# A change to a kernel

A Trainium2 kernel in raw Bass. Each change is traced through the code before it is run; then its result is given, and at the end why.

## The inputs

From the reference program:

~~~python
D_MODEL = 1024
BATCH = 1
SEQ = 512
DEPTH = 2
GRID_W = 64
N_HEADS = 16
N_KV_HEADS = 4
HEAD_DIM = D_MODEL // N_HEADS
GROUP = N_HEADS // N_KV_HEADS
Q_BLOCK = 128
ROPE_THETA = 10000.0
ATTN_QKV = N_HEADS * HEAD_DIM + 2 * N_KV_HEADS * HEAD_DIM
GLA_HEADS = 4
GLA_DK = D_MODEL // 2 // GLA_HEADS
GLA_DV = D_MODEL // GLA_HEADS
GLA_QK = GLA_HEADS * GLA_DK
GLA_V = GLA_HEADS * GLA_DV
GATE_RANK = 16
GATE_TAU = 16.0
GLA_CHUNK = 64
GLA_IN = 2 * GLA_QK + 2 * GLA_V + 2 * GATE_RANK
D_FF = 4 * D_MODEL
N_MIXERS = 2
N_ATTN = (DEPTH + 1) // 2
N_GLA = DEPTH // 2
EPS = 1e-6
DEPTH_2 = 1
CHUNK = 64
HEAD_DIM_2 = 64
A_HEADS = 4
A_LEFT_CHUNKS = 8
A_MAX_REL = 128
B_HEADS = 4
C_HEADS = 4
IDX_HEADS = 4
IDX_DIM = 64
TOPK_MAX = 256
N_BRANCH = 3
MIX_W = 256
D_FF_2 = 2816
CONV_W = 3
NEG = -1e30
N_IN = sum(COL_SIZES)
_drawn_inputs = setup_inputs
def setup_inputs(seed=0):
    out = dict(first_inputs(seed))
    for name, value in second_inputs(seed + 1).items():
        if name != "x":
            out[name + "_2"] = value
    return out
def setup_inputs(seed=0):
    import zlib
    import numpy as np
    out = dict(_drawn_inputs(seed))
    spreads = {}
    factors = {'attn_q_norm': 5.477,
     'attn_k_norm': 5.869,
     'b_ada_2': 2.711,
     'b_gate_2': 27.701,
     'rel_table_2': 4.588,
     'conv_b_2': 8.0,
     'gla_b_gate': 2.755}
    for name, (base, spread) in spreads.items():
        noise = np.random.default_rng([zlib.crc32(name.encode()), seed]).standard_normal(out[name].shape)
        drawn = base * np.exp(spread * noise) if base else spread * noise
        out[name] = __import__('jax').numpy.asarray(drawn.astype(out[name].dtype))
    for name, factor in factors.items():
        out[name] = (out[name] * factor).astype(out[name].dtype)
    return out
~~~

## The kernel

This version passes the check below. Parts that the changes do not touch are left out, as marked.

~~~python
from contextlib import ExitStack
import numpy as np
import concourse.bass as bass
import concourse.mybir as mybir
F32 = mybir.dt.float32
F32R = mybir.dt.float32r
ALU = mybir.AluOpType
ACT = mybir.ActivationFunctionType
AX = mybir.AxisListType.X
P = 128
S = 512
D = 1024
KT = D // P
# ... lines 14 to 29 left out
N_QKV, N_PROJ, N_MLP, N_GLA, N_MIX, N_GATE = 6, 4, 2 * MLP_UNITS, 13, 10, 16
N_FFN = 3 * FFN_UNITS
B_QKV = 0
B_WO0 = B_QKV + N_QKV
B_MLP0 = B_WO0 + N_PROJ
B_GLA = B_MLP0 + N_MLP
B_WO1 = B_GLA + N_GLA
B_MLP1 = B_WO1 + N_PROJ
B_MIX = B_MLP1 + N_MLP
B_GATE = B_MIX + N_MIX
B_WOUT = B_GATE + N_GATE
B_FFN = B_WOUT + N_PROJ
# ... lines 42 to 55 left out
def build(nc, xT_d, wb_d, ada_d, prm_d, con_d, rope_d, gup_d, rel_d, sel_d, out_d, upto=99):
    with ExitStack() as ctx:
        def sb(name, shape, dt=F32, scope=ctx):
            return scope.enter_context(nc.sbuf_tensor(name, shape, dt))
        def sem(name):
            return ctx.enter_context(nc.semaphore(name))
        x = sb("x", [P, KT, S])
        h_hi = sb("h_hi", [P, KT, S], F32R)
        h_lo = sb("h_lo", [P, KT, S], F32R)
# ... lines 65 to 71 left out
        gain2 = sb("gain2", [P, 4, KT])
        sq = sb("sq", [P, 2, 1024])
        rstd = sb("rstd", [P, S])
        cact = sb("cact", [P, KT])
        identr = sb("identr", [P, P], F32R)
        ps = ctx.enter_context(nc.psum_tensor("ps", [P, 8, S], F32))
# ... lines 78 to 86 left out
        with ExitStack() as scope:
            at_ = {n: sb(n, s, d, scope) for n, s, d in [
                ("a_kh", [P, 2, S], F32R), ("a_kl", [P, 2, S], F32R), ("a_qh", [P, 8, S], F32R), ("a_ql", [P, 8, S], F32R),
# ... lines 90 to 92 left out
            with ExitStack() as s2:
                at_.update({n: sb(n, s, F32, s2) for n, s in [
                    ("a_sq", [P, 2, 1024]), ("a_g", [P, 2, 1024]), ("a_rs", [P, 1024]), ("a_rot", [P, 1024]),
                    ("a_cos", [P, S]), ("a_sin", [P, S])]})
            with ExitStack() as s2:
                at_.update({n: sb(n, s, F32R, s2) for n, s in [("a_th", [P, 2, TT, S]), ("a_tl", [P, 2, TT, S])]})
# ... lines 99 to 101 left out
        with ExitStack() as scope:
            gl = {n: sb(n, s, F32, scope) for n, s in [
                ("g_q", [P, 2, GLA_H, S]), ("g_k", [P, 2, GLA_H, S]), ("g_v", [P, TT, D]), ("g_r", [P, KT, S]),
# ... lines 105 to 111 left out
        with ExitStack() as scope:
# ... lines 113 to 135 left out
            with ExitStack() as s2:
                mx.update({n: sb(n, s, d, s2) for n, s, d in [
                    ("x_mhi", [P, KT, S], F32R), ("x_mlo", [P, KT, S], F32R), ("x_gate", [P, 3, 1024], F32),
                    ("x_m", [P, 2, 1024], F32)]})
        ff = scoped([
            ("y", [P, KT, S], F32), ("f_hi", [P, 2, 2, S], F32R), ("f_lo", [P, 2, 2, S], F32R),
# ... lines 142 to 148 left out
        block_done = sem("block_done")
# ... lines 150 to 163 left out
        def split_hi(act, b, slot):
            act.wait_ge(w_in[slot], _land(b, slot))
            if not (isinstance(b, int) and b < 2):
                act.wait_ge(block_done, b - 1)
            act.activation(w_hi[:, slot], w_raw[:, slot], ACT.Copy).then_inc(hi_done, 1)
        def _land(b, slot):
            return 16 * (b // 2 + 1) if isinstance(b, int) else (b - slot) * 8 + 16
        def split_lo(dve, b, slot):
            dve.wait_ge(hi_done, b + 1)
            dve.tensor_tensor(w_lo[:, slot], w_raw[:, slot], w_hi[:, slot].bitcast(F32), ALU.subtract).then_inc(split_done, 1)
        def next_hi(act, b, slot):
            if not (isinstance(b, int) and b >= N_BLOCKS):
                split_hi(act, b, slot)
        def next_lo(dve, b, slot):
            if not (isinstance(b, int) and b >= N_BLOCKS):
                split_lo(dve, b, slot)
        def three(pe, out, w, h, start, stop):
            pe.matmul(out, w[0], h[0], start=start, stop=False)
            pe.matmul(out, w[0], h[1], start=False, stop=False)
# ... lines 183 to 197 stand in the diff
                out = ps[:, 2 * pair + t // 2, (t % 2) * 256:(t % 2) * 256 + width]
                for k in range(KT):
                    rows = slice(t * P, (t + 1) * P)
                    w = slice(k * 256, k * 256 + width)
                    pe.matmul(out, h_hi[:, k, rows], w_hi[:, slot, w], start=k == 0, stop=False)
                    pe.matmul(out, h_lo[:, k, rows], w_hi[:, slot, w], start=False, stop=False)
                    last = pe.matmul(out, h_hi[:, k, rows], w_lo[:, slot, w], start=False, stop=k == KT - 1)
            return last.then_inc(block_done, 1) if count else last
        def pair_(i):
            return ps[:, 2 * i:2 * i + 2, :]
        HH = (h_hi, h_lo)
        def squares(n):
            return ff["f_c"] if n == 7 else sq
        def act_square(act, n, j, src):
# ... lines 212 to 218 left out
        def pe_ssq(pe, n, j, bank):
            pe.wait_ge(n_sq, 4 * n + j + 1)
            for i in range(2):
                last = pe.matmul(ps[:, bank, :], ones[:], squares(n)[:, j % 2, i * S:(i + 1) * S],
                                 start=(j == 0 and i == 0), stop=(j == 3 and i == 1))
            last.then_inc(n_ssq, 1)
        def act_std(act, n, bank):
            act.wait_ge(n_ssq, 4 * n + 4)
            alink(act, act.activation(rstd[:], ps[:, bank, :], ACT.Ln, bias=pc("eps"), scale=1.0 / D))
# ... lines 228 to 230 left out
        def act_norm_h(act, n, m, bank, shift=None):
            act_std(act, n, bank)
            for k in range(KT):
                act.wait_ge(n_row, 8 * m + k + 1)
                if shift is None:
                    act.activation(h_hi[:, k, :], trow[:, k % 4], ACT.Copy).then_inc(n_hi, 1)
                else:
                    act.activation(h_hi[:, k, :], trow[:, k % 4], ACT.Identity, bias=shift[:, k:k + 1]).then_inc(n_hi, 1)
        def dve_norm_h(dve, n, m, gain, shift=None):
            dve_rstd(dve, n)
            for k in range(KT + 2):
                if k < KT:
# ... lines 243 to 246 left out
                if k >= 2:
# ... lines 248 to 250 left out
                    hi = h_hi[:, i, :].bitcast(F32)
                    if shift is None:
                        dve.tensor_tensor(h_lo[:, i, :], trow[:, i % 4], hi, ALU.subtract).then_inc(n_app, 1)
                    else:
                        dve.scalar_tensor_tensor(out=h_lo[:, i, :], in0=trow[:, i % 4], scalar=shift[:, i:i + 1], in1=hi,
                                                 op0=ALU.add, op1=ALU.subtract).then_inc(n_app, 1)
        def dve_norm_x(dve, n, gain):
            dve_rstd(dve, n)
            for k in range(KT):
                dve.scalar_tensor_tensor(out=x[:, k, :], in0=x[:, k, :], scalar=gain[:, k:k + 1], in1=rstd[:],
                                         op0=ALU.mult, op1=ALU.mult).then_inc(n_app, 1)
        def dve_norm_add(dve, n, gain):
            dve_rstd(dve, n)
            for k in range(KT + 1):
                if k < KT:
                    if k >= 4:
                        dve.wait_ge(n_app, 8 * n + k - 3)
                    dve.scalar_tensor_tensor(out=trow[:, k % 4], in0=y[:, k, :], scalar=gain[:, k:k + 1], in1=rstd[:],
                                             op0=ALU.mult, op1=ALU.mult).then_inc(y_row, 1)
                if k >= 1:
                    i = k - 1
                    dve.wait_ge(y_row, 8 * ynorms[n] + i + 1)
                    dve.tensor_tensor(x[:, i, :], x[:, i, :], trow[:, i % 4], ALU.add).then_inc(n_app, 1)
# ... lines 274 to 305 stand in the diff
                self.heads, self.causal, self.wide = heads, causal, wide
                self.nmax, self.total, self.rinv, self.ph, self.pl, self.th, self.tl = nmax, total, rinv, ph, pl, th, tl
                self.n = TT * heads
                self.S, self.top, self.exp, self.ri, self.hi, self.lo, self.T, self.th_c, self.tl_c, self.PV, self.oh, self.ol = (
                    sem(name + k) for k in ("_scores", "_max", "_exp", "_rinv", "_p_hi", "_p_lo", "_turned", "_t_hi", "_t_lo", "_pv", "_o_hi", "_o_lo"))
            def part(self, ap, u):
                n = self.tiles(u) * P
                return ap[:, u % 2 * 3 * P:u % 2 * 3 * P + n] if self.causal else ap[:, u % 2, 0:n]
            def tiles(self, u):
                return u % TT + 1 if self.causal else TT
        def pair_block(half, k):
            base, last = (0, 1) if half == 0 else (3 * P, 3)
            return base + 2 * P * k, P if k == last else 2 * P
        def turned_places(A, th, u):
            qt, n = u % TT, A.tiles(u)
# ... lines 321 to 332 left out
        def pe_attend(pe, A, u0, u1, operands, values_of, first, second=None, third=None, fill=None):
            def scores(u):
                head, qt = divmod(u, TT)
                if u == u0:
                    first()
                if u >= 2:
                    pe.wait_ge(A.exp if not A.causal else A.top, u - 1)
                r = slice(64 * (head % 2), 64 * (head % 2) + 64)
                qh, ql, kh, kl = operands(head)
                q, nk = slice(qt * P, (qt + 1) * P), A.tiles(u) * P
                three(pe, ps[:, 6 + u % 2, 0:nk], (qh[r, q], ql[r, q]), (kh[r, 0:nk], kl[r, 0:nk]), True, True).then_inc(A.S, 1)
            def turn(u):
# ... lines 345 to 348 left out
                for src, bank in ((A.ph, 2), (A.pl, 4)):
                    for c in range(A.tiles(u)):
                        w = slice(c * P, (c + 1) * P)
                        last = pe.transpose(ps[:, bank + u % 2, w].bitcast(F32R), A.part(src, u)[:, w], identr[:])
                last.then_inc(A.T, 1)
            def values(u):
                head, c = divmod(u, TT)
                if u == u0 + (0 if A.wide else 1) and third is not None:
                    third()
                if c < 2 and head >= 2:
                    pe.wait_ge(A.ol, head - 1)
# ... lines 360 to 374 left out
            for s in range(u0, u1 + lag):
                if s < u1:
                    scores(s)
                if s == u0 + 1 and second is not None:
# ... lines 379 to 381 left out
                if s == u1 + 2 and fill is not None:
                    fill()
                if u0 <= s - lag < u1 and (A.wide or (s - lag) % 2):
                    values(s - lag)
        def act_attend(act, A, u0, u1, source, dst, beside=None):
            def probs(u):
                act.wait_ge(A.top, u + 1)
                if u >= 3 and not A.causal:
                    act.wait_ge(A.lo, u - 2)
                n = A.tiles(u) * P
                act.activation(p_s[:, u % 3, 0:n], source(u), ACT.Exp, bias=A.nmax[:, u:u + 1],
                               accum_out=A.total[:, u:u + 1]).then_inc(A.exp, 1)
            def hi(u):
                act.wait_ge(A.ri, u + 1)
                if u >= 2:
                    act.wait_ge(A.T, u - 1)
                n = A.tiles(u) * P
                act.activation(A.part(A.ph, u), p_s[:, u % 3, 0:n], ACT.Copy, scale=A.rinv[:, u:u + 1]).then_inc(A.hi, 1)
            def turned(u):
                act.wait_ge(A.T, u + 1)
                wait_turned(act, A, u)
                src = ps[:, 2 + u % 2, :].rearrange("p (c q) -> p c q", q=P)
                for dst_, c, n in turned_places(A, A.th, u):
                    ins = act.activation(dst_, src[:, c:c + n, :], ACT.Copy)
                ins.then_inc(A.th_c, 1)
                if A.causal:
                    src = ps[:, 4 + u % 2, :].rearrange("p (c q) -> p c q", q=P)
                    for dst_, c, n in turned_places(A, A.tl, u):
                        ins = act.activation(dst_, src[:, c:c + n, :], ACT.Copy)
                    ins.then_inc(A.tl_c, 1)
            def out(head):
                r = slice(64 * (head % 2), 64 * (head % 2) + 64)
                act.wait_ge(A.PV, (TT if A.wide else 2) * (head + 1))
                act.activation(dst(head)[0][r], ps[r, head % 2, :], ACT.Copy).then_inc(A.oh, 1)
            lag = 9 if A.wide else 6
            for s in range(u0, u1 + lag):
                if u0 <= s - 4 < u1:
                    turned(s - 4)
                if u0 <= s - 1 < u1:
                    hi(s - 1)
                if s < u1:
                    probs(s)
                if u0 <= s - lag < u1 and (s - lag) % TT == TT - 1:
                    out((s - lag) // TT)
                if beside is not None:
                    beside(s)
        def dve_attend(dve, A, u0, u1, top, dst, beside=None):
            def rinv(u):
                dve.wait_ge(A.exp, u + 1)
                dve.reciprocal(A.rinv[:, u:u + 1], A.total[:, u:u + 1]).then_inc(A.ri, 1)
            def lo(u):
                dve.wait_ge(A.hi, u + 1)
                dve.wait_ge(A.ri, u + 1)
                if u >= 2:
                    dve.wait_ge(A.T, u - 1)
                n = A.tiles(u) * P
                dve.scalar_tensor_tensor(out=A.part(A.pl, u), in0=p_s[:, u % 3, 0:n], scalar=A.rinv[:, u:u + 1],
                                         in1=A.part(A.ph, u).bitcast(F32), op0=ALU.mult, op1=ALU.subtract).then_inc(A.lo, 1)
            def turned(u):
                if A.causal:
                    return
                dve.wait_ge(A.T, u + 1)
                wait_turned(dve, A, u)
                src = ps[:, 4 + u % 2, :].rearrange("p (c q) -> p c q", q=P)
                for dst_, c, n in turned_places(A, A.tl, u):
                    ins = dve.tensor_copy(dst_, src[:, c:c + n, :])
                ins.then_inc(A.tl_c, 1)
            def out(head):
                r = slice(64 * (head % 2), 64 * (head % 2) + 64)
                dve.wait_ge(A.oh, head + 1)
                hi, low = dst(head)
                dve.tensor_tensor(low[r], ps[r, head % 2, :], hi[r].bitcast(F32), ALU.subtract).then_inc(A.ol, 1)
            lag = 9 if A.wide else 6
            for s in range(u0, u1 + lag):
                if u0 <= s - 2 < u1:
                    lo(s - 2)
                if u0 <= s - 4 < u1:
                    turned(s - 4)
                if u0 <= s - 1 < u1:
                    rinv(s - 1)
                if s < u1:
                    top(s)
                if u0 <= s - lag < u1 and (s - lag) % TT == TT - 1:
                    out((s - lag) // TT)
                if beside is not None:
                    beside(s)
        A1 = Attention("a", 16, False, True, at_["a_nmax"], at_["a_sum"], at_["a_rinv"], at_["a_ph"], at_["a_pl"], at_["a_th"], at_["a_tl"])
        a_v_hi, a_v_lo, a_raw, a_aux, a_rs, a_rows, a_qhi, a_ready = map(sem, (
            "a_v_hi", "a_v_lo", "a_raw", "a_aux", "a_rs_s", "a_rows", "a_qhi", "a_ready"))
        V_BLOCK = N_QKV - 1
        two = lambda ap: ap.rearrange("p (a s) -> p a s", a=2)
        def attn_pe(pe):
            def aux(j):
# ... lines 475 to 480 left out
                for i in range(2):
                    pe.matmul(ps[:, 4 + i, :], mat(HALVES), at_["a_sq"][:, a % 2, i * S:(i + 1) * S], start=True, stop=True)
                for i in range(2):
                    last = pe.matmul(ps[:, 6 + i, :], mat(ROT_A), at_["a_g"][:, a % 2, i * S:(i + 1) * S], start=True, stop=True)
                last.then_inc(a_aux, 1)
            for j in range(N_QKV):
                b = B_QKV + j
                if j >= 2:
                    pe.wait_ge(a_raw, j - 1)
                if j == V_BLOCK:
                    pe_token_block(pe, b, b % 2, j % 2)
                else:
                    pe_block(pe, b, b % 2, HH, j % 2, rows=0 if j == 0 else None)
                if j >= 1:
                    aux(j - 1)
# ... lines 496 to 505 stand in the diff
                act.wait_ge(a_aux, a + 1)
                if a >= 1:
                    act.wait_ge(a_rows, a)
                alink(act, act.activation(two(at_["a_rs"][:]), ps[:, 4:6, :], ACT.Ln, bias=pc("eps"), scale=1.0 / HD))
                act.activation(at_["a_rs"][:], at_["a_rs"][:], ACT.Exp, scale=-0.5).then_inc(a_rs, 1)
            def q_hi(j):
                a = j
                act.wait_ge(a_rows, a + 1)
                dst = at_["a_kh"][:] if a == 0 else at_["a_qh"][:, 2 * a - 2:2 * a]
                act.activation(dst, two(at_["a_rot"][:]), ACT.Copy).then_inc(a_qhi, 1)
            for j in range(N_QKV):
                b = B_QKV + j
                act.wait_ge(block_done, b + 1)
                if j == V_BLOCK:
                    act.activation(at_["a_vh"][:], ps[:, 2:4, :].rearrange("p a (b n) -> p (a b) n", n=256), ACT.Copy).then_inc(a_v_hi, 1)
                else:
                    a = j
                    if a >= 2:
                        act.wait_ge(a_aux, a - 1)
                        act.wait_ge(a_ready, a - 1)
# ... lines 526 to 536 stand in the diff
                dve.wait_ge(a_aux, a + 1)
                if a == 0:
                    dve.wait_ge(rope_in, 32)
                if a >= 1:
                    dve.wait_ge(a_qhi, a)
                for i in range(2):
                    g = at_["a_g"][:, a % 2, i * S:(i + 1) * S]
                    dve.tensor_tensor(g, g, at_["a_cos"][:], ALU.mult)
                    ins = dve.tensor_tensor(at_["a_rot"][:, i * S:(i + 1) * S], ps[:, 6 + i, :], at_["a_sin"][:], ALU.mult)
                link(dve, ins)
                link(dve, dve.tensor_tensor(at_["a_rot"][:], at_["a_rot"][:], at_["a_g"][:, a % 2], ALU.add))
                dve.wait_ge(a_rs, a + 1)
                dve.scalar_tensor_tensor(out=at_["a_rot"][:], in0=at_["a_rot"][:], scalar=1.0 if j == 0 else HD ** -0.5,
                                         in1=at_["a_rs"][:], op0=ALU.mult, op1=ALU.mult).then_inc(a_rows, 1)
                dve.wait_ge(a_rows, a + 1)
                dve.wait_ge(a_qhi, a + 1)
                hi = at_["a_kh"][:] if a == 0 else at_["a_qh"][:, 2 * a - 2:2 * a]
                lo = at_["a_kl"][:] if a == 0 else at_["a_ql"][:, 2 * a - 2:2 * a]
                dve.tensor_tensor(lo, two(at_["a_rot"][:]), hi.bitcast(F32), ALU.subtract).then_inc(a_ready, 1)
                dve.wait_ge(a_ready, a + 1)
            for j in range(N_QKV):
                b = B_QKV + j
                if j == V_BLOCK:
# ... lines 560 to 572 stand in the diff
            if not (isinstance(u, int) and u < 2):
                pe.wait_ge(m_relu, c - 1)
            pe_block(pe, b, slot, HH, par, rows=rows)
        def mlp_out(pe, i, u, par, b, slot, after=None):
            c = MLP_UNITS * i + u
            pe.wait_ge(m_lo, c + 1)
            pe.wait_ge(split_done, b + 1)
            for q in range(4):
                if not (isinstance(u, int) and u == 0 and q < 2):
                    pe.wait_ge(m_add, 4 * c + q - 1)
                for k in range(2):
                    for n in range(2):
                        last = three(pe, ps[:, 4 + 2 * (q % 2) + n, :], wtile(slot, k * 1024 + (2 * q + n) * P),
                                     (ml["m_hi"][:, par, k, :], ml["m_lo"][:, par, k, :]), k == 0, k == 1)
                last.then_inc(m_out if q < 3 else block_done, 1)
                if after is not None:
                    after(q)
        def mlp_pe(pe, i, b0, n, after_norm=None):
            mlp_in(pe, i, 0, 0, b0, b0 % 2, rows=8 * (n - 1))
# ... lines 592 to 607 left out
        def mlp_act_in(act, i, u, par, b, slot, more=True):
            c = MLP_UNITS * i + u
            act.wait_ge(block_done, b + 1)
            if not (isinstance(u, int) and i == 0 and u < 2):
                act.wait_ge(m_lo, c - 1)
            act.activation(ml["m_r"][:, par].rearrange("p (a s) -> p a s", a=2), pair_(par), ACT.Relu).then_inc(m_relu, 1)
# ... lines 614 to 618 left out
        def mlp_act(act, i, b0, n):
# ... lines 620 to 631 left out
            next_hi(act, b0 + 2 * u + 3, (b0 + 1) % 2)
        def mlp_dve_add(dve, i, u, q, b):
# ... lines 634 to 636 left out
            else:
                dve.wait_ge(block_done, b + 1)
# ... lines 639 to 641 left out
            dve.tensor_tensor(xd, xd, pair_(2 + q % 2), ALU.add).then_inc(m_add, 1)
        def mlp_dve_in(dve, i, u, par, b, slot, prev=True):
# ... lines 644 to 659 left out
        def mlp_dve(dve, i, b0):
# ... lines 661 to 671 left out
            next_lo(dve, b0 + 2 * u + 3, (b0 + 1) % 2)
        g_ev, g_ev2, g_log, g_xr, g_x2, g_b, g_e1, g_e2, g_qk = map(sem, (
            "g_ev", "g_ev2", "g_logits", "g_x_ready", "g_soft", "g_cum", "g_exp", "g_expn", "g_qk"))
        g_aT, g_ac, g_az, g_am, g_kd, g_kT, g_kc, g_ckv, g_st, g_O, g_sq, g_ss, g_rt, g_oh, g_ol, g_row = map(sem, (
# ... lines 676 to 688 left out
        def gla_pe(pe, b0, rows):
# ... lines 690 to 698 left out
            for j in range(N_GLA):
# ... lines 700 to 706 left out
                else:
                    pe_block(pe, b, b % 2, HH, j % 2, rows=rows if j == 0 else None, ntiles=1 if j == 0 else 2)
# ... lines 709 to 713 left out
            def within(h):
                for d in range(2):
                    e, bank = 2 * h + d, half_of(h) + 2 * d
# ... lines 717 to 719 left out
                    for t in range(TT):
                        w = slice(t * P, (t + 1) * P)
                        last = pe.matmul(ps[:, bank, w], qk("g_k", d)[:, h, w], qk("g_q", d)[:, h, w], start=True, stop=True)
                    last.then_inc(g_aT, 1)
                    pe.wait_ge(g_kd, e + 1)
                    for t in range(TT):
                        w = slice(t * P, (t + 1) * P)
                        last = pe.transpose(ps[:, bank + 1, w], gl["g_kd"][:, d, w], mat(IDENT))
                    last.then_inc(g_kT, 1)
            within(0)
            for h in range(GLA_H):
# ... lines 731 to 742 left out
                bank = half_of(h)
                pe.wait_ge(g_am, 2 * (h + 1))
                pe.wait_ge(g_st, 2 * h + 1)
                for i in range(2):
                    vcol = slice(h * 256 + i * P, h * 256 + (i + 1) * P)
                    for t in range(TT):
                        for d in range(2):
                            pe.matmul(ps[:, bank + i, t * P:(t + 1) * P], gl["g_v"][:, t, vcol], gl["g_a"][:, d, t, :],
                                      start=t == 0 and d == 0, stop=False)
                pe.wait_ge(g_st, 2 * h + 2)
                for i in range(2):
                    for n in range(NCH):
                        todo = [d for d in range(2) if n != (0 if d == 0 else NCH - 1)]
                        for d in todo:
                            last = pe.matmul(ps[:, bank + i, n * CH:(n + 1) * CH], gl["g_s"][:, d, n, i * P:(i + 1) * P],
# ... lines 758 to 762 left out
                for i in range(2):
                    last = pe.matmul(ps[:, bank + 2, :], ones[:], sq[:, 0, i * S:(i + 1) * S], start=i == 0, stop=i == 1)
                last.then_inc(g_ss, 1)
        def gla_act(act, b0):
# ... lines 767 to 784 left out
            for j in range(N_GLA):
                b = b0 + j
                act.wait_ge(block_done, b + 1)
                if j == 0:
                    act.activation(gl["g_z"][:], ps[0:32, 0, :], ACT.Copy).then_inc(g_ev, 1)
                elif j < 5:
                    t, i = ("g_q", 2 * (j - 1)) if j < 3 else ("g_k", 2 * (j - 3))
                    act.activation(gl[t][:, 0, i:i + 2, :], pair_(j % 2), ACT.Copy, scale=GLA_DK ** -0.5 if j < 3 else 1.0).then_inc(g_ev, 1)
                elif j < 9:
                    c = 256 * (j - 5)
                    act.activation(gl["g_v"][:, :, c:c + 256], pair_(j % 2).rearrange("p a (b n) -> p (a b) n", n=256), ACT.Copy).then_inc(g_ev, 1)
                else:
                    i = 2 * (j - 9)
                    act.activation(gl["g_r"][:, i:i + 2, :], pair_(j % 2), ACT.Silu).then_inc(g_ev, 1)
                next_hi(act, b + 2, b % 2)
# ... lines 800 to 815 left out
            for h in range(GLA_H):
# ... lines 817 to 829 left out
                for i in range(2):
                    act.wait_ge(g_row, 2 * h + i + 1)
                    act.activation(h_hi[:, 2 * h + i, :], gl["g_r"][:, 2 * h + i, :], ACT.Copy).then_inc(g_oh, 1)
        def gla_dve(dve, b0):
            def cumulate(d):
# ... lines 835 to 837 left out
                for h in range(GLA_H):
                    ins = dve.tensor_tensor_scan(gl["g_t"][:, h, :], con[:, RESET:RESET + S], gl["g_x"][:, h, :], 0.0, ALU.mult, ALU.add)
# ... lines 840 to 846 left out
                else:
# ... lines 848 to 850 left out
                    dve.tensor_tensor(chunks(gl["g_t"][:]), chunks(gl["g_t"][:]), tot, ALU.add).then_inc(g_b, 1)
# ... lines 852 to 855 left out
            for j in range(N_GLA):
                b = b0 + j
                next_lo(dve, b + 2, b % 2)
# ... lines 859 to 887 left out
            def states(h, d):
                prev = None
                for i, n in enumerate(chunks_of(d)):
# ... lines 891 to 893 left out
                    if prev is None:
                        ins = dve.tensor_copy(gl["g_s"][:, d, to, :], chunk_bank(h, d, n))
                    else:
                        ins = dve.scalar_tensor_tensor(out=gl["g_s"][:, d, to, :], in0=gl["g_s"][:, d, prev, :],
                                                       scalar=gl["g_dec"][:, d, h, n:n + 1], in1=chunk_bank(h, d, n), op0=ALU.mult, op1=ALU.add)
# ... lines 899 to 911 left out
            def gated(h):
# ... lines 913 to 916 left out
                for i in range(2):
# ... lines 918 to 920 left out
                    dve.tensor_tensor(h_lo[:, f, :], gl["g_r"][:, f, :], h_hi[:, f, :].bitcast(F32), ALU.subtract).then_inc(g_ol, 1)
# ... lines 922 to 935 left out
        def gla_pool(pool):
            for h in range(GLA_H):
                for d in range(2):
# ... lines 939 to 941 left out
                    pool.affine_select(out=v, in_=v, compare_op=ALU.is_ge, fill=0.0, base=0, pattern=[[0, TT], [sign, P]],
# ... lines 943 to 945 left out
        def ada_pool(pool, half):
# ... lines 947 to 952 left out
            for j in range(j0, j0 + HALF_ADA):
                pool.wait_ge(ada_in[j % 2], 16 * (j // 2 + 1))
                for k in range(KT):
                    w = ml["ada_w"][:, j % 2, k * 256:(k + 1) * 256]
                    i = KT * j + k
# ... lines 958 to 964 left out
                    else:
                        pool.wait_ge(ada_acc_s, i)
                        ins = pool.tensor_tensor(acc, acc, ml["ada_t"][:, k % 2], ALU.add)
# ... lines 968 to 970 left out
        def ada_pe(pe, half):
            pe.wait_ge(ada_acc_s, KT * HALF_ADA * (half + 1))
# ... lines 973 to 975 left out
        def ada_dve(dve, half):
            dve.wait_ge(ada_sum, half + 1)
            n = 2 * HALF_ADA
            link(dve, dve.tensor_tensor(modT[:, n * half:n * half + n], ps[:, 3, 0:n], pc("b_ada", n * half, n), ALU.add))
            for i, (at, one) in enumerate(((8, 1.0), (16, 0.0))):
                last = dve.scalar_tensor_tensor(out=gain2[:, 2 * half + i, :], in0=modT[:, n * half + at:n * half + at + 8], scalar=one,
                                                in1=pc("norm_g", 8 * (2 * half + i), 8), op0=ALU.add, op1=ALU.mult)
# ... lines 983 to 989 left out
        X_PAIR = {7: 3, 9: 0, 8: 1}
# ... lines 991 to 1007 left out
        def mix_pe(pe, b0):
# ... lines 1009 to 1015 left out
            def blk(j):
                b, pair = b0 + j, X_PAIR.get(j, j % 2)
                if 2 <= j < 5:
                    pe.wait_ge(x_raw, j - 1)
                elif j == 7:
                    pe.wait_ge(X.top, 4 * TT)
                elif j == 9:
                    pe.wait_ge(X.ol, 4)
                elif j >= 5:
                    pe.wait_ge(x_ev, j - 4)
                if j == 3:
                    pe_token_block(pe, b, b % 2, 1, width=136, count=False)
                    for k in range(KT):
                        last = three(pe, ps[:, 6, :], wtile(b % 2, k * 256 + P), (h_hi[:, k, :], h_lo[:, k, :]), k == 0, k == KT - 1)
                    last.then_inc(block_done, 1)
                elif j in (6, 9):
                    pe_token_block(pe, b, b % 2, pair)
                else:
                    pe_block(pe, b, b % 2, HH, pair, rows=40 if j == 0 else None)
# ... lines 1035 to 1057 left out
            pe_attend(pe, X, 0, 4 * TT, x_operands, x_values, first=lambda: pe.wait_ge(x_ev, 3), second=lambda: blk(6),
                      third=lambda: pe.wait_ge(x_ev, 4), fill=lambda: blk(7))
            pe.wait_ge(X.ol, 4)
# ... lines 1061 to 1065 left out
            pe_attend(pe, X, 4 * TT, 12 * TT, x_operands, x_values, first=lambda: pe.wait_ge(x_ev, 6), second=lambda: blk(9),
                      third=lambda: pe.wait_ge(x_ev, 7))
        def mix_act(act, b0):
            def tokens(i, n0, n1):
                return pair_(i).rearrange("p a (b n) -> p (a b) n", n=256)[:, :, n0:n1]
            def take(j):
                b = b0 + j
                act.wait_ge(block_done, b + 1)
                if j < 3:
                    if j >= 1:
                        act.wait_ge(x_rot, j)
                    act.activation(two(mx["x_g"][:]), pair_(X_PAIR.get(j, j % 2)), ACT.Copy).then_inc(x_raw, 1)
# ... lines 1078 to 1087 left out
                else:
                    if j == 4:
                        act.wait_ge(x_ready, 2)
                    act.activation(mx["b_kh" if j in (4, 7) else "b_qh"][:], pair_(X_PAIR.get(j, j % 2)), ACT.Copy).then_inc(x_hi, 1)
                if j not in (6, 9):
                    next_hi(act, b + 2, b % 2)
# ... lines 1094 to 1109 left out
            def beside(u0, j):
                def work(s):
                    if s == u0 + 1:
                        take(j)
                    if s == u0 + 3:
                        next_hi(act, b0 + j + 2, (b0 + j) % 2)
                return work
            source = lambda u: p_s[:, u % 3, 0:X.tiles(u) * P]
            for j in range(6):
                take(j)
            act_attend(act, X, 0, 4 * TT, source, x_dst, beside(0, 6))
            take(7)
            take(8)
            act_attend(act, X, 4 * TT, 12 * TT, source, x_dst, beside(4 * TT, 9))
        def mix_dve(dve, b0):
            def tokens(i, n0, n1):
                return pair_(i).rearrange("p a (b n) -> p (a b) n", n=256)[:, :, n0:n1]
            def rope(a):
# ... lines 1128 to 1138 left out
                dve.tensor_tensor(dst, two(mx["x_rot"][:]), two(mx["x_g"][:]), ALU.add).then_inc(x_rot, 1)
# ... lines 1140 to 1147 left out
            def index_scores():
                for i, (qt, h) in enumerate(SCORES):
# ... lines 1150 to 1155 left out
                    else:
                        dve.scalar_tensor_tensor(out=sc, in0=trow[:, i % 3, 0:n], scalar=w, in1=sc, op0=ALU.mult, op1=ALU.add).then_inc(i_acc, 1)
                    dve.wait_ge(i_acc, i + 1)
                    if h == 3:
                        link(dve, dve.tensor_tensor(sc[:, n - P:n], sc[:, n - P:n], mat(ADMIT), ALU.add))
# ... lines 1161 to 1175 left out
            def top(u):
                head, qt = divmod(u, TT)
                h, n = head % 4, X.tiles(u) * P
# ... lines 1179 to 1182 left out
                scaled = lambda lo, hi, add: dve.scalar_tensor_tensor(out=sc[:, lo:hi], in0=s_[:, lo:hi], scalar=HD ** -0.5, in1=add,
                                                                      op0=ALU.mult, op1=ALU.add)
                if head >= 8:
                    ins = scaled(0, n, mat(ADMIT) if qt == 0 else mask_of(qt))
                elif head < 4:
                    if qt == 0:
                        ins = scaled(0, n, mx["x_bias"][:, h, P:2 * P])
                    else:
                        ins = scaled(n - 2 * P, n, mx["x_bias"][:, h, :])
                        if n > 2 * P:
                            ins = dve.tensor_scalar(sc[:, 0:n - 2 * P], s_[:, 0:n - 2 * P], HD ** -0.5, pc("rel_far", h), ALU.mult, ALU.add)
                else:
                    link(dve, scaled(0, n, mx["x_neg"][:, h, 0:n]))
                    ins = dve.tensor_tensor(sc[:, n - P:n], sc[:, n - P:n], mat(CAUSAL), ALU.add)
                link(dve, ins)
                dve.tensor_reduce(X.nmax[:, u:u + 1], sc, AX, ALU.max, negate=True).then_inc(X.top, 1)
            def take(j):
# ... lines 1200 to 1205 left out
                else:
# ... lines 1207 to 1209 left out
                    else:
                        k = "b_k" if j in (4, 7) else "b_q"
                        dve.tensor_tensor(mx[k + "l"][:], pair_(X_PAIR.get(j, j % 2)), mx[k + "h"][:].bitcast(F32), ALU.subtract).then_inc(x_ev, 1)
                if j in (1, 2, 3):
                    rope(j - 1)
                if j not in (6, 9):
                    next_lo(dve, b + 2, b % 2)
                if j == 3:
# ... lines 1218 to 1220 left out
                    for t in range(TT):
                        w = slice(t * P, (t + 1) * P)
                        ins = dve.tensor_tensor_scan(CUM[:, w], ones[0:4, :], f[:, w], 0.0 if t == 0 else CUM[:, t * P - 1:t * P], ALU.mult, ALU.add)
# ... lines 1224 to 1232 left out
            def beside(u0, j, turns):
                def work(s):
                    if s == u0 + 1:
                        take(j)
                    if s == u0 + 3:
                        next_lo(dve, b0 + j + 2, (b0 + j) % 2)
# ... lines 1239 to 1244 left out
            for h in range(4):
                ins = dve.tensor_tensor(mx["x_bias"][:, h, P:2 * P], mx["x_bias"][:, h, P:2 * P], mat(ADMIT), ALU.add)
            link(dve, ins)
            dve_attend(dve, X, 0, 4 * TT, top, x_dst, beside(0, 6, BESIDE))
            take(7)
            take(8)
            dve_attend(dve, X, 4 * TT, 12 * TT, top, x_dst, beside(4 * TT, 9, BESIDE_B))
        t_sig, t_use, t_sum, t_hi, t_lo = map(sem, ("t_gate", "t_used", "t_merged", "t_hi", "t_lo"))
        def merge_pe(pe, b0):
            pe.wait_ge(X.ol, 12)
            for p in range(4):
                for br in range(3):
                    b, i = b0 + 4 * p + br, 6 * p + br
                    if i >= 2:
                        if br < 2:
                            pe.wait_ge(t_use, 3 * p - 1 + br)
                        else:
                            pe.wait_ge(t_sig, 3 * p + 1)
                    pe_block(pe, b, b % 2, HH, i % 2)
                b = b0 + 4 * p + 3
                pe.wait_ge(split_done, b + 1)
                for br in range(3):
# ... lines 1267 to 1269 left out
                    else:
                        pe.wait_ge(t_use, 3 * p + 1)
# ... lines 1272 to 1275 left out
                    last.then_inc(t_br if br < 2 else block_done, 1)
        t_br = sem("t_branch")
        def merge_act(act, b0):
            for p in range(4):
                for br in range(3):
                    b = b0 + 4 * p + br
                    act.wait_ge(block_done, b + 1)
# ... lines 1283 to 1288 left out
                    next_hi(act, b + 2, b % 2)
                act.wait_ge(t_sum, p + 1)
                act.activation(mx["x_mhi"][:, 2 * p:2 * p + 2, :], two(mx["x_m"][:, p % 2]), ACT.Copy).then_inc(t_hi, 1)
                next_hi(act, b0 + 4 * p + 5, (b0 + 1) % 2)
        def merge_dve(dve, b0):
            for p in range(4):
                for br in range(3):
                    next_lo(dve, b0 + 4 * p + br + 2, (b0 + br) % 2)
                m = mx["x_m"][:, p % 2]
                for br in range(3):
                    if br < 2:
                        dve.wait_ge(t_br, 2 * p + br + 1)
                    else:
                        dve.wait_ge(block_done, b0 + 4 * p + 4)
                    dve.wait_ge(t_sig, 3 * p + br + 1)
                    if br == 0 and p >= 2:
                        dve.wait_ge(t_lo, p - 1)
# ... lines 1306 to 1308 left out
                    dve.tensor_tensor(two(out), two(g), pair_((br + 1) % 2), ALU.mult).then_inc(t_use, 1)
                    dve.wait_ge(t_use, 3 * p + br + 1)
                    if br >= 1:
                        ins = dve.tensor_tensor(m, m, g, ALU.add)
# ... lines 1313 to 1316 left out
                dve.tensor_tensor(mx["x_mlo"][:, 2 * p:2 * p + 2, :], two(m), mx["x_mhi"][:, 2 * p:2 * p + 2, :].bitcast(F32),
                                  ALU.subtract).then_inc(t_lo, 1)
                next_lo(dve, b0 + 4 * p + 5, (b0 + 1) % 2)
        f_pr, f_ce, f_t1, f_conv, f_ge, f_gm, f_hs, f_ls, f_out, f_add, y_zero = map(sem, (
            "f_params", "f_current", "f_tap1", "f_conv", "f_gelu", "f_gated", "f_h_hi", "f_h_lo", "f_out", "f_added", "y_zero"))
        def ffn_up(pe, u, b, slot, rows=None):
            for which, pair in ((0, 0), (1, 1)):
                if not (isinstance(u, int) and u == 0):
                    pe.wait_ge((f_conv, f_gm)[which], u)
                pe_block(pe, b + which, (slot + which) % 2, HH, pair, rows=rows if which == 0 else None)
        def ffn_down(pe, u, b, slot, after=None):
            pe.wait_ge(f_ls, u + 1)
            pe.wait_ge(split_done, b + 1)
            for q in range(4):
# ... lines 1331 to 1336 left out
                last.then_inc(f_out if q < 3 else block_done, 1)
                if after is not None:
# ... lines 1339 to 1343 left out
        def ffn_pe(pe, b0, n):
            ffn_up(pe, 0, b0, b0 % 2, rows=56)
# ... lines 1346 to 1358 left out
        def ffn_act(act, b0, n):
            def unit(u, b, d, first=False, last=False):
                slot = (b0 if first else b0 + 3 * d - 1) % 2
                p_ = d % 2
                act.wait_ge(block_done, b + 1)
# ... lines 1364 to 1376 left out
                if not first and not last:
                    split_hi(act, b + 4, slot)
            unit(0, b0, 0, first=True)
# ... lines 1380 to 1388 left out
        def ffn_dve(dve, b0):
# ... lines 1390 to 1393 left out
            def add(u, q, b):
                if q < 3:
                    dve.wait_ge(f_out, u * 3 + (q + 1))
                else:
                    dve.wait_ge(block_done, b + 1)
# ... lines 1399 to 1401 left out
                dve.tensor_tensor(yd, yd, pair_(2 + q % 2), ALU.add).then_inc(f_add, 1)
            def unit(u, b, d, first=False, last=False):
                slot = (b0 if first else b0 + 3 * d - 1) % 2
                p_ = d % 2
                dve.wait_ge(f_ce, u + 1)
                for tap, shift, s_ in ((1, 1, f_t1), (0, 2, f_conv)):
                    for i in range(2):
                        c = ff["f_c"][:, p_, i * S + shift:(i + 1) * S]
                        ins = dve.scalar_tensor_tensor(out=c, in0=ps[:, i, 0:S - shift], scalar=ff["f_prm"][:, p_, 4 * i + tap:4 * i + tap + 1],
                                                       in1=c, op0=ALU.mult, op1=ALU.add)
# ... lines 1412 to 1417 left out
                dve.wait_ge(block_done, b + 2)
# ... lines 1419 to 1421 left out
                dve.tensor_tensor(two(ff["f_r"][:, p_]), two(ff["f_c"][:, p_]), pair_(1), ALU.mult).then_inc(f_gm, 1)
                if not first:
                    add(u - 1, 0, b + 2)
                split_lo(dve, b + 3, 1 - slot)
                if not first:
                    add(u - 1, 1, b + 2)
# ... lines 1428 to 1430 left out
                if not first:
                    add(u - 1, 2, b + 2)
                    add(u - 1, 3, b + 2)
# ... lines 1434 to 1439 left out
            unit(0, b0, 0, first=True)
# ... lines 1441 to 1446 left out
            for q in range(4):
                add(u, q, b0 + 3 * u + 2)
# ... lines 1449 to 1452 left out
        def pe_sums(pe, n, bank):
            for j in range(4):
                pe_ssq(pe, n, j, bank)
# ... lines 1456 to 1458 left out
def program(nc, block, e):
# ... lines 1460 to 1463 left out
    def _(sp):
# ... lines 1465 to 1471 left out
        sp.dma_start(e["at_"]["a_cos"][:], e["rope_d"][0]).then_inc(e["rope_in"], 16)
        sp.dma_start(e["at_"]["a_sin"][:], e["rope_d"][1]).then_inc(e["rope_in"], 16)
# ... lines 1474 to 1501 left out
        last = {2: 8, 3: 16, 4: 24, 5: 32, 6: 56, 7: 72}[min(upto, 7)]
# ... lines 1503 to 1511 left out
    def _(pool):
        pool.memset(e["ones"][:], 1.0).then_inc(e["ones_set"], 1)
        if upto >= 3:
            pool.wait_ge(e["A1"].ol, 16)
# ... lines 1516 to 1518 left out
        if upto >= 5:
            pool.wait_ge(e["g_ol"], 8)
            e["ada_pool"](pool, 1)
    @block.scalar
    def _(act):
# ... lines 1524 to 1533 left out
        e["act_proj"](act, 0, B_WO0, 1, x, 6)
# ... lines 1535 to 1537 left out
        if upto >= 4:
# ... lines 1539 to 1541 left out
            e["act_proj"](act, 1, B_WO1, 3, x, 6)
# ... lines 1543 to 1545 left out
        if upto >= 6:
# ... lines 1547 to 1552 left out
            e["act_proj"](act, 2, B_WOUT, 6, e["y"], 6)
# ... lines 1554 to 1561 left out
    def _(dve):
# ... lines 1563 to 1570 left out
        e["dve_proj"](dve, 0, B_WO0, x, True)
# ... lines 1572 to 1574 left out
        if upto >= 4:
# ... lines 1576 to 1578 left out
            e["dve_proj"](dve, 1, B_WO1, x, True)
        if upto >= 5:
            e["dve_norm_h"](dve, 3, 3, gain("norm_mlp", 1))
            e["mlp_dve"](dve, 1, B_MLP1)
        if upto >= 6:
            e["dve_norm_x"](dve, 4, gain("final", 0))
            e["ada_dve"](dve, 1)
            e["dve_norm_h"](dve, 5, 4, e["gain2"][:, 0], shift(0))
            e["mix_dve"](dve, B_MIX)
            e["merge_dve"](dve, B_GATE)
            e["dve_proj"](dve, 2, B_WOUT, e["y"], False)
            e["dve_norm_add"](dve, 6, e["gain2"][:, 1])
        if upto >= 7:
            e["dve_norm_h"](dve, 7, 5, e["gain2"][:, 2], shift(1))
            e["ffn_dve"](dve, B_FFN)
            e["dve_norm_add"](dve, 8, e["gain2"][:, 3])
    @block.tensor
    def _(pe):
# ... lines 1597 to 1609 stand in the diff
        if upto >= 6:
# ... lines 1611 to 1617 stand in the diff
def pack_block(w):
    return w.reshape(KT, P, 256).transpose(1, 0, 2).reshape(P, 2048)
def pack_wide(w):
    return w.reshape(2, P, 1024).transpose(1, 0, 2).reshape(P, 2048)
def columns(v):
    return v.reshape(-1, P).T
def zeros(*shape):
    return np.zeros(shape, np.float32)
def weight_blocks(i):
    out = []
    cols = lambda w, order=None: [pack_block(w[:, 256 * j:256 * j + 256]) for j in range(w.shape[1] // 256)]
    w = i["attn_w_qkv"][0]
    heads = [8 * (t // 4) + 4 * par + t % 4 for t in range(8) for par in range(2)]
    wq = np.concatenate([w[:, 64 * h:64 * h + 64] for h in heads], 1)
    out += [pack_block(w[:, 1024:1280])] + cols(wq) + [pack_block(w[:, 1280:1536])]
# ... lines 1633 to 1728 left out
~~~

## The check

Each version is built for the chip and then run in the instruction-level simulator with its race detector on. The run must end, and the outputs must be finite and agree with the reference within bounds. A version can fail by a data race, a semaphore race, a deadlock, NaN or inf, wrong values, a read of memory that it has not written, or a refusal by the build. The simulator fills memory that was never written with NaN and refuses most reads of bytes that still belong to an earlier tile.

## Change 1, to the kernel above

~~~diff
--- before.py
+++ after.py
@@ -183,15 +183,17 @@
             return pe.matmul(out, w[1], h[0], start=False, stop=stop)
         def wtile(slot, at):
             return w_hi[:, slot, at:at + P], w_lo[:, slot, at:at + P]
-        def pe_block(pe, b, slot, hh, pair, rows=None, ntiles=2):
+        def pe_block(pe, b, slot, hh, pair, rows=None, ntiles=2, each=None, tiles=range(KT)):
             pe.wait_ge(split_done, b + 1)
-            for k in range(KT):
+            for k in tiles:
                 if rows is not None:
                     pe.wait_ge(n_app, rows + k + 1)
+                if each is not None:
+                    each(k)
                 for n in range(ntiles):
                     last = three(pe, ps[:, 2 * pair + n, :], wtile(slot, k * 256 + n * P),
                                  (hh[0][:, k, :], hh[1][:, k, :]), k == 0, k == KT - 1)
-            return last.then_inc(block_done, 1)
+            return last.then_inc(block_done, 1) if KT - 1 in tiles else last
         def pe_token_block(pe, b, slot, pair, width=256, count=True):
             pe.wait_ge(split_done, b + 1)
             for t in range(TT):
@@ -274,32 +276,35 @@
         y_row = sem("y_row")
         ynorms = {6: 0, 8: 1}
         proj_ev = sem("proj_ev")
-        def pe_proj(pe, i, b0, hh, n, bank, ready):
+        def proj_pair(i, j):
+            return 3 if (i, j) == (0, 0) else j % 2
+        def pe_proj(pe, i, b0, hh, n, bank, each, tiles=range(KT)):
             for j in range(4):
                 b = b0 + j
-                if j == 0:
-                    ready()
                 if j >= 2:
                     pe.wait_ge(proj_ev, 4 * i + j - 1)
-                pe_block(pe, b, b % 2, hh, j % 2)
+                pe_block(pe, b, b % 2, hh, proj_pair(i, j), each=each if j == 0 else None, tiles=tiles if j == 0 else range(KT))
                 if j >= 1:
                     pe_ssq(pe, n, j - 1, bank)
             pe_ssq(pe, n, 3, bank)
         def act_proj(act, i, b0, n, src, bank):
             for j in range(4):
                 b = b0 + j
-                next_hi(act, b + 2, b % 2)
+                if j < 3:
+                    next_hi(act, b + 2, b % 2)
                 act.wait_ge(proj_ev, 4 * i + j + 1)
                 act_square(act, n, j, src)
+                if j == 3:
+                    next_hi(act, b + 2, b % 2)
         def dve_proj(dve, i, b0, dst, add):
             for j in range(4):
                 b = b0 + j
                 dve.wait_ge(block_done, b + 1)
                 d = dst[:, 2 * j:2 * j + 2, :]
                 if add:
-                    dve.tensor_tensor(d, d, pair_(j % 2), ALU.add).then_inc(proj_ev, 1)
+                    dve.tensor_tensor(d, d, pair_(proj_pair(i, j)), ALU.add).then_inc(proj_ev, 1)
                 else:
-                    dve.tensor_copy(d, pair_(j % 2)).then_inc(proj_ev, 1)
+                    dve.tensor_copy(d, pair_(proj_pair(i, j))).then_inc(proj_ev, 1)
                 next_lo(dve, b + 2, b % 2)
         class Attention:
             def __init__(self, name, heads, causal, wide, nmax, total, rinv, ph, pl, th, tl):
@@ -496,10 +501,15 @@
             pe.wait_ge(ident_set, 1)
             pe.wait_ge(a_v_lo, 1)
             pe.wait_ge(a_rows, V_BLOCK)
-            pe_attend(pe, A1, 0, A1.n,
-                      lambda h: (at_["a_qh"][:, h // 2], at_["a_ql"][:, h // 2], at_["a_kh"][:, h // 8], at_["a_kl"][:, h // 8]),
+            def operands(h):
+                if h == 4:
+                    pe.wait_ge(a_ready, V_BLOCK)
+                return at_["a_qh"][:, h // 2], at_["a_ql"][:, h // 2], at_["a_kh"][:, h // 8], at_["a_kl"][:, h // 8]
+            def project():
+                pe_block(pe, B_WO0, B_WO0 % 2, HH, proj_pair(0, 0), each=lambda k: pe.wait_ge(A1.ol, 2 * k + 2), tiles=range(KT - 1))
+            pe_attend(pe, A1, 0, A1.n, operands,
                       lambda h, c: (at_["a_vh"][:, c, P * (h // 8):P * (h // 8) + P], at_["a_vl"][:, c, P * (h // 8):P * (h // 8) + P]),
-                      lambda: pe.wait_ge(a_ready, 5))
+                      first=lambda: pe.wait_ge(a_ready, 2), fill=project)
         def attn_act(act):
             def root(j):
                 a = j
@@ -526,11 +536,13 @@
                     act.activation(two(at_["a_sq"][:, a % 2]), pair_(j % 2), ACT.Square)
                     act.activation(two(at_["a_g"][:, a % 2]), pair_(j % 2), ACT.Copy,
                                    scale=pc("kg" if j == 0 else "qg")).then_inc(a_raw, 1)
-                next_hi(act, b + 2, b % 2)
+                if j < V_BLOCK:
+                    next_hi(act, b + 2, b % 2)
                 if j >= 1:
                     root(j - 1)
                     q_hi(j - 1)
-            act_attend(act, A1, 0, A1.n, lambda u: ps[:, 6 + u % 2, :], lambda h: (h_hi[:, h // 2], h_lo[:, h // 2]))
+            act_attend(act, A1, 0, A1.n, lambda u: ps[:, 6 + u % 2, :], lambda h: (h_hi[:, h // 2], h_lo[:, h // 2]),
+                       lambda s: next_hi(act, B_WO0 + 1, (B_WO0 + 1) % 2) if s == 6 else None)
         def attn_dve(dve):
             def rope(j):
                 a = j
@@ -560,13 +572,15 @@
                     dve.wait_ge(a_v_hi, 1)
                     dve.tensor_tensor(at_["a_vl"][:], ps[:, 2:4, :].rearrange("p a (b n) -> p (a b) n", n=256),
                                       at_["a_vh"][:].bitcast(F32), ALU.subtract).then_inc(a_v_lo, 1)
-                next_lo(dve, b + 2, b % 2)
+                if j < V_BLOCK:
+                    next_lo(dve, b + 2, b % 2)
                 if j >= 1:
                     rope(j - 1)
             def top(u):
                 dve.wait_ge(A1.S, u + 1)
                 dve.tensor_reduce(A1.nmax[:, u:u + 1], ps[:, 6 + u % 2, :], AX, ALU.max, negate=True).then_inc(A1.top, 1)
-            dve_attend(dve, A1, 0, A1.n, top, lambda h: (h_hi[:, h // 2], h_lo[:, h // 2]))
+            dve_attend(dve, A1, 0, A1.n, top, lambda h: (h_hi[:, h // 2], h_lo[:, h // 2]),
+                       lambda s: next_lo(dve, B_WO0 + 1, (B_WO0 + 1) % 2) if s == 6 else None)
         m_relu, m_sq, m_hi, m_lo, m_out, m_add = map(sem, ("m_relu", "m_sq", "m_hi_s", "m_lo_s", "m_out", "m_add"))
         def mlp_in(pe, i, u, par, b, slot, rows=None):
             c = MLP_UNITS * i + u
@@ -1597,13 +1611,13 @@
         pe.wait_ge(e["ones_set"], 1)
         e["pe_sums"](pe, 0, 2)
         e["attn_pe"](pe)
-        e["pe_proj"](pe, 0, B_WO0, e["HH"], 1, 6, lambda: pe.wait_ge(e["A1"].ol, 16))
+        e["pe_proj"](pe, 0, B_WO0, e["HH"], 1, 6, lambda k: pe.wait_ge(e["A1"].ol, 2 * k + 2), tiles=(KT - 1,))
         if upto >= 3:
             e["mlp_pe"](pe, 0, B_MLP0, 2)
             e["ada_pe"](pe, 0)
         if upto >= 4:
             e["gla_pe"](pe, B_GLA, 16)
-            e["pe_proj"](pe, 1, B_WO1, e["HH"], 3, 6, lambda: pe.wait_ge(e["g_ol"], 8))
+            e["pe_proj"](pe, 1, B_WO1, e["HH"], 3, 6, lambda k: pe.wait_ge(e["g_ol"], k + 1))
         if upto >= 5:
             e["mlp_pe"](pe, 1, B_MLP1, 4)
             e["ada_pe"](pe, 1)
@@ -1611,7 +1625,7 @@
             e["pe_sums"](pe, 5, 2)
             e["mix_pe"](pe, B_MIX)
             e["merge_pe"](pe, B_GATE)
-            e["pe_proj"](pe, 2, B_WOUT, (e["mx"]["x_mhi"], e["mx"]["x_mlo"]), 6, 6, lambda: pe.wait_ge(e["t_lo"], 4))
+            e["pe_proj"](pe, 2, B_WOUT, (e["mx"]["x_mhi"], e["mx"]["x_mlo"]), 6, 6, lambda k: pe.wait_ge(e["t_lo"], k // 2 + 1))
         if upto >= 7:
             e["pe_sums"](pe, 7, 2)
             e["ffn_pe"](pe, B_FFN, 8)
~~~

### Trace

**Step 1. The hunks.**
- `pe_block`: gains `each` (a wait per k) and `tiles`; increments `block_done` only if k = 7 is in `tiles`.
- `proj_pair`: (0,0) uses pair 3 (banks 6, 7), every other block `j % 2`. `pe_proj` drops the single `ready()` and passes `each` to j = 0. `act_proj` moves `next_hi` of j = 3 behind the square. `dve_proj` reads `proj_pair`.
- `attn_pe`: `first` waits `a_ready` 2, head 4 waits `a_ready` 5; `project` runs k = 0..6 of block 6 as `fill`.
- `attn_act`, `attn_dve`: the split of block 7 moves from j = 5 to s == 6 of the attention.
- `program`: projection 0 does k = 7 only at j = 0; projection 1 waits `g_ol >= k + 1`; projection 2 waits `t_lo >= k // 2 + 1`.

**Step 2. `pe_block`.** With `tiles=range(7)`, start is at k = 0, stop never, no increment. With `tiles=(7,)`, start is False, stop True, and `last.then_inc(block_done, 1)` follows. Block 6 counts once. Other callers keep `range(KT)`, so their result is unchanged.

**Step 3. Banks 6, 7 for block 6.** Do the last scores, u = 62 and 63 in `ps[:, 6 + u % 2]`, still have readers when `project` starts? `fill` runs at s = 66. The `A1.ol >= 2` wait of k = 0 is no help. The turns of the last units depend on `A.ph`, whose `hi(63)` waits `A.ri >= 64`, which follows `A.exp >= 64`, the last read of bank 7; `A.top` comes before that. The call of `turn` in the loop and its waits are in left-out lines, as is the wide `lag` of the tensor queue; the place after s = 65 fits a turn of lag 2 or 3. Nothing printed contradicts it.

**Step 4. Can the fill deadlock?** k = 6 waits `A1.ol >= 14`, heads 0..13. Head 13 ends at u = 55. The scalar queue emits `out(13)` at s = 64, after `turned(60)` and `hi(63)`, which want turns up to 61. Values of u = 55 are queued before s = 66 for any lag up to 10. No printed line makes a cycle. k needs heads 2k and 2k+1 in `h_hi[:, k]`, and `2 * k + 2` is exactly that count.

**Step 5. Between fill and k = 7.** Remaining values write banks 0 and 1, leaving the open group in 6 and 7 alone. Then k = 7 waits `A1.ol >= 16`. Block j = 1 takes banks 2, 3, whose turned readers precede the last values. `pe_ssq(1, 0, 6)` starts bank 6 after `n_sq >= 5`; that square waits `proj_ev >= 1`, which is the vector read of pair 3. Block j = 2 on banks 0, 1 comes after `A1.ol >= 16`. Ordered.

**Step 6. `a_ready` and the splits.** `a_ready >= 2` covers k and q block 1, that is `a_qh[:, 0:2]`, heads 0..3. Head 4 reads `a_qh[:, 2]` after `a_ready >= 5`. For block 7, j = 4 splits block 6 and s = 6 splits block 7, so order in `hi_done` and `split_done` is kept; `split_hi` waits `block_done >= 6`, met by the V block. The moved `next_hi` at j = 3 waits `proj_ev`, which the vector engine increments before its `next_lo`, so no cycle.

**Step 7. Projection 1.** Block j = 0 writes banks 0, 1 after `g_ol >= 1`, where it used to need 8. Head 3's output is in `ps[:, half_of(3) + i]`, read later. `half_of` is left out. If it gives head 3 the upper half, the lower half's last readers would plausibly be state reads covered by `pe.wait_ge(g_st, 2 * h + 2)` = 8; if it gives the lower half, unread output is overwritten. The printed lines do not decide. Operands are fine: f = 2h + i rises with `g_ol`.

**Step 8. Projection 2: which banks are busy?** Block j = 0 of `B_WOUT` takes `proj_pair(2, 0)` = 0, banks 0, 1. The old `t_lo >= 4` put it behind every vector read of the merge. What orders it now? At p = 3 the vector engine does `dve.tensor_tensor(two(out), two(g), pair_((br + 1) % 2), ALU.mult).then_inc(t_use, 1)`. For br = 0 that reads pair 1 (count 10), for br = 1 pair 0 (count 11), for br = 2 pair 1 (count 12). So banks 0, 1 are free once `t_use >= 11`.

Within the merge the next p has this guard: `pe.wait_ge(t_use, 3 * p - 1 + br)` with br = 0 gives 3p - 1, for p = 3 value 8, the br = 1 read of p = 2. After p = 3 no further trip supplies 11.

**Step 9. The tensor queue from there.** At p = 3, br = 2 it waits `t_use >= 3 * p + 1` = 10, then issues matmuls into pair 1. Next comes `pe_proj(2)`: j = 0 has no `proj_ev` wait. `pe_block` waits `split_done >= B_WOUT + 1`. Does that imply 11? `merge_dve` calls `next_lo(dve, b0 + 4 * p + br + 2, ...)` for br = 2 at p = 3, block `B_GATE + 16` = `B_WOUT`, at the top of the trip, before the multiplies. Its partner `next_hi` on the scalar engine waits `block_done` `b - 1`, i.e. gate blocks only. So the split can be finished before the br = 1 multiply is even issued.

Then `each(0)` waits `t_lo >= 1`, met at p = 0. k = 0..1 pass on 1, k = 2..3 on 2, k = 4..5 on 3. Those last need only p = 0, 1, 2. Only k = 6 asks for `t_lo >= 4`.

**Step 10. Is there another chain?** Program order on the tensor queue puts the new write after the br = 2 matmuls are issued; those need count 10 only, by the printed `else`. Lines 1267-1269 and 1272-1275 are left out; the former are the other branch of that `else`, the latter stand with the matmuls, and pair 1 needs no count of 11. The vector engine waits `t_br >= 8` for br = 1, then streams 1024 fp32 elements per partition out of PSUM, while the tensor engine has only the short br = 2 products before writing banks 0, 1 with start at k = 0. Nothing printed orders the read and the write. The Trainium skill's PSUM page says a tensor-engine write and a vector read in one bank and quadrant collide, and the hardware does not arbitrate.

**Step 11. Weighing.** The attention change holds on its printed lines. Projection 1 is undecided. Projection 2 lost the only wait that covered the p = 3, br = 1 read of banks 0, 1; the matmul of k = 0 may overwrite a branch product still being read. The forecast is a data race on PSUM, reported by the detector ahead of any value comparison.

Verdict before the run: it fails with a data race (chance of passing: 8 in 100).

### Result

The version failed with a data race.

~~~text
PsumBankConflict: PSUM bank conflict (core 0): DVE READ(ps) and the earlier PE WRITE(ps) both use PSUM bank 0, partitions 0-31, and nothing orders them: the earlier instruction is PE instruction #7901 and engine DVE is only synchronized with PE instructions through #7886.
Prior Instruction I-13341 :  PE Matmult out=[dt.float32@ps_set:[[4096, 128], [1, 512]]] in=[dt.float32r@x_mhi_set:[[4096, 128], [1, 512]], dt.float32r@w_lo_set+2048:[[4096, 128], [1, 128]]] start_tensor_calc=False stop_tensor_calc=False tile_size=(128, 128) tile_position=(0, 0) 
Current Instruction I-5981 : DVE TensorTensor wait:S[t_gate]>=11 out=[dt.float32@x_gate_set+1024:[[3072, 128], [1, 1024]]] in=[dt.float32@x_gate_set+1024:[[3072, 128], [1, 1024]], dt.float32@ps_set:[[4096, 128], [1, 1024]]] op=AluOpType.mult  update:S[t_used]++1
~~~

## Trying a fix

Steps 8 to 10 found it: the multiply with `t_gate` >= 11 reads `ps` bank 0, and PE #7901, fed by `x_mhi`, is a matmul of projection 2. DVE is synchronized only through #7886. The tensor queue needs `t_use >= 11` before `pe_proj` starts.

~~~diff
--- before.py
+++ after.py
@@ -1289,4 +1289,5 @@
                                          (mx["x_yhi"][:, 2 * br + k, :], mx["x_ylo"][:, 2 * br + k, :]), k == 0, k == 1)
                     last.then_inc(t_br if br < 2 else block_done, 1)
+            pe.wait_ge(t_use, 11)
         t_br = sem("t_branch")
         def merge_act(act, b0):
~~~

The wait ends `merge_pe`, so block j = 0 writes banks 0 and 1 only after the last vector read of pair 0. Pair 1 stays covered by `t_lo >= 4` at k = 6. The tensor queue has already issued every product that count 11 needs, so no cycle arises, and the later increment to 12 follows the counted ones on the same engine. The run had already passed projections 0 and 1; a hidden fault after this point is the remaining risk. Chance of passing: 91 in 100.

The patched version passed the check.

The run confirms that the wait for `t_use` at 11 closes the conflict, and it met no second fault; the patched version was not run on a chip. The patch cures: it asks exactly the count that frees banks 0 and 1 and keeps the waits per k. It gives up only the overlap of the first products of projection 2 with the reads up to that count. No run tested the hunks of projections 0 and 1 alone.

## Why change 1 failed

The rule that decides the case is on the Trainium skill's PSUM page: a tensor-engine write and a vector read in one bank and quadrant must not coincide, and the hardware does not hold either back. Before the change, the single wait for `t_lo` at 4 protected these lines, since the vector engine reaches that count only after all its multiplies. A chip would be exposed to wrong data and error 1004 (not run).

The trace in hindsight. The forecast was right, by the right cause. Steps 8 to 10 decided it.

Step 9 is false in "Only k = 6 asks for `t_lo >= 4`": k = 7 gives 7 // 2 + 1 = 4 too; k = 6 is merely the first. The finding is unaffected.

Step 3 rested on the left-out calls of `turn`, step 7 on the unprinted `half_of`, and steps 9 and 10 on the unprinted conditions around the `else`. The patched version keeps projections 0 and 1 as changed, so the simulator met no fault there; that settles nothing about the chip.

To carry over. When one full wait before a block is replaced by a wait per operand slice, check what else the old wait ordered: here it also kept the block's PSUM banks free of the previous stage's last reader.
